# A change to a kernel

A Trainium2 kernel in Tile. Each change is traced through the code before it is run; then its result is given, and at the end why.

## The inputs

From the reference program:

~~~python
D_MODEL = 1024
BATCH = 1
SEQ = 256
DEPTH = 2
GRID_W = 64
CTX_LEN = 256
HEAD_DIM = 64
ATTN_WIDTH = D_MODEL // 2
N_HEADS = ATTN_WIDTH // HEAD_DIM
KV_HEADS = N_HEADS // 4
Q_PER_KV = N_HEADS // KV_HEADS
KV_WIDTH = KV_HEADS * HEAD_DIM
WINDOW = 128
ATTN_BLOCK = WINDOW
ATTN_SCALE = HEAD_DIM ** -0.5
ROPE_BASE = 10000.0
ROPE_PAIRS = HEAD_DIM // 4
SSM_WIDTH = D_MODEL // 4
SSM_GROUP = 16
SSM_GROUPS = SSM_WIDTH // SSM_GROUP
SSM_STATE = 64
LOG_DT_MIN = math.log(1e-3)
LOG_DT_MAX = math.log(1e-1)
CONV_WIDTH = D_MODEL // 4
CONV_K = 3
MIX_WIDTH = ATTN_WIDTH + SSM_WIDTH + CONV_WIDTH
Q_END = ATTN_WIDTH
K_END = Q_END + KV_WIDTH
V_END = K_END + KV_WIDTH
U_END = V_END + SSM_WIDTH
GB_END = U_END + CONV_WIDTH
GC_END = GB_END + CONV_WIDTH
IN_COLS = GC_END + CONV_WIDTH
SPLITS = (Q_END, K_END, V_END, U_END, GB_END, GC_END)
D_FF = ((8 * D_MODEL // 3 + 127) // 128) * 128
MACARON = 0.5
N_MOD = 9
EPS = 1e-6
NEG_INF = -1e30
~~~

The reference program's inputs, by name, type and shape:

~~~text
x: float32 [1, 256, 1024]
c: float32 [1, 1024]
ctx: float32 [1, 256, 1024]
c_ctx: float32 [1024]
w_ada: float32 [2, 1024, 9216]
b_ada: float32 [2, 9216]
norm_pre: float32 [2, 3, 1024]
norm_post: float32 [2, 3, 1024]
ffn_w_gate: float32 [2, 2, 1024, 2816]
ffn_w_up: float32 [2, 2, 1024, 2816]
ffn_w_down: float32 [2, 2, 2816, 1024]
w_in: float32 [2, 1024, 1792]
w_out: float32 [2, 1024, 1024]
attn_sink: float32 [2, 8]
ssm_lambda_re: float32 [2, 2, 16, 64]
ssm_lambda_im: float32 [2, 2, 16, 64]
ssm_log_step: float32 [2, 2, 16]
ssm_b_re: float32 [2, 2, 16, 64, 16]
ssm_b_im: float32 [2, 2, 16, 64, 16]
ssm_c_re: float32 [2, 2, 16, 16, 64]
ssm_c_im: float32 [2, 2, 16, 16, 64]
ssm_d: float32 [2, 256]
ssm_w_glu: float32 [2, 256, 256]
ssm_b_glu: float32 [2, 256]
conv_w: float32 [2, 3, 256]
~~~

## The kernel

This version passes the check below. Parts that the changes do not touch are left out, as marked.

~~~python
import math
from contextlib import ExitStack, contextmanager
import concourse.bass as bass
import concourse.tile as tile
from concourse import mybir
from concourse._compat import with_exitstack
F32 = mybir.dt.float32
F32R = mybir.dt.float32r
BF16 = mybir.dt.bfloat16
I32 = mybir.dt.int32
AF = mybir.ActivationFunctionType
OP = mybir.AluOpType
AX = mybir.AxisListType
PSUM = bass.MemoryType.PSUM
ENG = mybir.EngineType
NOSYNC = mybir.DependencyInfo(mybir.DependencyClass.NoSync, mybir.DependencyReason.DATA)
DRAM = bass.MemoryType.DRAM
D = 1024
KD = 8
NF = 22
NL = 2
SEQ = 256
CTX = 256
T = 512
EPS = 1e-6
SCALE = 64 ** -0.5
CH = 8
FGROUPS = (tuple(range(0, 5)), tuple(range(5, 10)), tuple(range(10, 15)), tuple(range(15, 22)))
RF = -27.0 / 1024
MAGIC_ROUND = 12582912.0
RAW = 4
WB = 6
FIRST = 3
SKEW_IN = 4
SLOTS = 39
ORDERED = (ENG.DVE, ENG.Activation, ENG.Pool, ENG.SP)
PO = (0, 1)
PI = (0, 1)
IP = ((), ())
KPAIRS = ((4, 5), (0, 1), (2, 6), (7, 3))
LP = (0, 1)
LT = 4
QSPLIT = (True, False)
PROG = (
    "q1 t10 u t10 U v t8 s0 t12 t8 t9 q0 q3 t11 k t12 s1 S2 w2 t9 t13 t11 t13 o0 S0 S5 T2 b0 q2 o1 V2 T5 w1 S1 b1 "
    "T0 w0 V5 S8 V0 T1 S11 e000 e050 e040 S3 T8 e210 e250 e100 e150 e140 V1 e110 e010 V8 w3 g S4 T11 e220 e120 e260 "
    "e060 e020 e340 e320 e160 e360 e270 e070 e170 w4 T3 V11 w5 T4 e370 e350 e300 e200 e130 e030 y10 e400 e240 y00 "
    "e330 S6 e310 e440 e470 e430 e410 e420 e450 V3 y30 e460 S7 e230 e550 y20 e500 T6 w7 e570 w6 e510 y40 e630 e660 "
    "e750 e540 e520 S10 e720 e740 e650 T7 e560 e760 e770 e700 S9 V6 e640 e730 e620 V4 e741 e610 e600 e771 e711 T9 "
    "e710 e670 e530 e611 y50 e751 V7 T10 e721 e361 y60 e621 e541 e701 y70 e651 e761 x0 z W1 V10 V9 e551 e601 e671 z "
    "e571 e631 e521 e731 e511 e561 e461 e661 e371 e641 e421 e201 y61 e241 W0 e341 e411 e531 e441 e301 e221 e431 "
    "e401 e451 e311 e471 e501 e331 z e131 e321 e121 e351 e251 e271 y71 e231 e261 e001 e211 y41 y51 z e161 e011 e151 "
    "e101 y31 e171 y21 e111 e141 y11 e021 e051 e071 e031 e041 e061 y01 x1",
    "t10 t8 S0 u t10 U S1 s0 r r t9 r r t8 r t12 v t12 t9 T0 S3 s1 S2 t11 T1 t11 V0 t13 t13 r r S4 r o0 S5 T2 S6 V1 "
    "o1 b0 r T4 V2 T3 V4 r b1 T5 S7 V5 r V3 T6 e001 e105 r e104 e011 e004 e100 r T7 e005 e002 e014 e101 e000 e012 g "
    "V7 r V6 e016 e006 e013 e017 e007 e015 e003 e107 e010 x0 e115 e102 e103 e114 e106 e112 e111 e117 e116 e113 e110 "
    "x1",
)
QP = ()
LPF = 4
TORD = (ENG.Activation, ENG.DVE)
UD = ((1, 0),)
UP = (1, 3, 5, 7)
KORD = (0, 4, 1, 5, 2, 6, 3, 7)
DTA = (5.93, 7.0, 6.64)
YB = (2.2, 2.43, 9.63)
YP = (45.0, 8.0, 4.12, 5.43, 8.37, 8.88, 12.75)
YS = ((6.42, 1.34, 4.28, 18.82, 6.31, 3.09, 0.29, 3.43, 7.65), (6.0, 2.0, 4.0, 16.0, 16.0, 4.0, 2.0, 4.0, 8.0))
YA = (1.0, 5.0, 0.1)
ND = 3
NDL = 2
FD = 1
class Trunk:
    def __init__(self, ctx, tc, a, out):
        self.tc, self.nc, self.a, self.out = tc, tc.nc, a, out
        self.n = 0
        self.streams = []
        self.pause = False
        P = lambda name, bufs, **k: ctx.enter_context(tc.tile_pool(name=name, bufs=bufs, **k))
        self.const = P("const", 1)
        self.slots = P("slots", SLOTS)
        self.small = P("small", 2)
        self.wpool = P("w", WB)
        self.mm = P("mm", 6, space=PSUM)
        self.ms = P("ms", 2, space=PSUM)
        self.dram = P("dram", 1, space=DRAM)
    def nm(self, s):
        self.n += 1
        return f"{s}_{self.n}"
    def slot(self, s="s", dt=F32, shape=(128, 512)):
        return self.slots.tile(list(shape), dt, name=self.nm(s), tag="s")
    def ps(self, s="p"):
        return self.mm.tile([128, 512], F32, name=self.nm(s), tag="mm")
    def pm(self, s="m"):
        return self.ms.tile([128, 512], F32, name=self.nm(s), tag="ms")
    def cst(self, name, shape, dt=F32):
        return self.const.tile(list(shape), dt, name=name)
    def tiny(self, s, w, dt=F32):
        return self.small.tile([128, w], dt, name=self.nm(s), tag=f"t_{s}_{w}_{dt}")
    def carve(self, s, w, dt=F32):
        if not self.scratch:
            t = self.slot("scr")
            self.scratch = [t[:, i * w:(i + 1) * w] for i in range(512 // w)]
        t = self.scratch.pop()
        return t if dt == F32 else t.bitcast(dt)
    def wraw(self, src, cols=1024):
        w = self.wpool.tile([128, 1024], F32, name=self.nm("wr"), tag="wr", bufs=RAW)
        self.nc.sync.dma_start(w[:, :cols], src)
        return w
    def wsplit(self, src, cols=1024, pool=False):
        nc = self.nc
        w = self.wraw(src, cols)
        h = self.wpool.tile([128, 1024], F32R, name=self.nm("wh"), tag="wh")
        nc.scalar.activation(h[:, :cols], w[:, :cols], AF.Copy)
        lo = self.wpool.tile([128, 1024], F32R, name=self.nm("wl"), tag="wl")
        eng = nc.gpsimd if pool else nc.vector
        eng.tensor_tensor(lo[:, :cols], w[:, :cols], h.bitcast(F32)[:, :cols], op=OP.subtract)
        return h, lo
    def split(self, x, lo, hi, pool=False):
        nc = self.nc
        xh = self.slot("xh", F32R)
        nc.scalar.activation(xh[:, lo:hi], x[:, lo:hi], AF.Copy)
        xl = self.slot("xl", F32R)
        (nc.gpsimd if pool else nc.vector).tensor_tensor(xl[:, lo:hi], x[:, lo:hi], xh.bitcast(F32)[:, lo:hi], op=OP.subtract)
        return xh, xl
    def mm3(self, p, w, acts, lo, hi, ks=None, start=True, stop=True, o=None):
        nc = self.nc
        o = lo if o is None else o
        po = p[:, o:o + hi - lo]
        wh, wl = w
        last = len(acts) - 1
        for i, (xh, xl) in enumerate(acts):
            k = ks[i] if ks else i
            c = slice(k * 128, k * 128 + 128)
            mm = lambda a_, x_, st, sp: nc.tensor.matmul(po, a_[:, c], x_[:, lo:hi], start=st, stop=sp,
                                                         skip_group_check=True)
            mm(wh, xh, start and i == 0, False)
            mm(wh, xl, False, False)
            mm(wl, xh, False, stop and i == last)
            self.tick(3 * (hi - lo) / 2370)
    def side(self, *gens, low=False):
        q = [list(gens), 0.0, 0.0, low]
        self.streams.append(q)
        return q
    def advance(self, q):
        while q[0]:
            try:
                q[2] = next(q[0][0])
                q[1] = 0.0
                return
            except StopIteration:
                q[0].pop(0)
        if q in self.streams:
            self.streams.remove(q)
    def tick(self, dt):
        for q in list(self.streams):
            if self.pause and q[3]:
                continue
            q[1] += dt
            if q[1] >= q[2]:
                self.advance(q)
    def drain(self, q):
        while q[0]:
            self.advance(q)
    def setup(self):
        nc, a = self.nc, self.a
        self.x = self.cst("x", [128, KD, T])
        self.ident = self.cst("ident", [128, 128])
        self.cv = self.cst("cv", [128, KD, 2])
        self.vec = self.cst("vec", [128, NL, 6, KD])
        self.bada = self.cst("bada", [128, NL, 9, KD])
        nc.gpsimd.dma_start(self.vec, a["vec"])
        nc.gpsimd.dma_start(self.bada, a["b_ada"])
        nc.scalar.dma_start(self.cv, a["cvecT"])
        nc.scalar.dma_start(self.ident, a["k_ident"])
        for d in range(0, KD, 2):
            nc.sync.dma_start(self.x[:, d:d + 2], a["xT"][:, d:d + 2])
        self.xall = self.x
        self.x = [self.x[:, d] for d in range(KD)]
        self.sb = self.cst("sb", [128, 2, D])
        self.junk = self.cst("junk", [128, D], BF16)
        self.W, self.V, self.M, self.R = {}, {}, {}, {}
        self.tpr = self.cst("tpr", [128, 80])
        self.ones = self.cst("ones", [128, 128])
        nc.vector.memset(self.ones, 1.0)
        self.identb = self.cst("identb", [128, 128], BF16)
        self.mod = [self.cst(f"mod{l}", [128, 9, KD, 2]) for l in range(NL)]
        self.gs = [[self.cst(f"gs{l}{s}", [128, KD, 2]) for s in range(3)] for l in range(NL)]
        self.pv = [[self.cst(f"pv{l}{s}", [128, KD, 2]) for s in range(3)] for l in range(NL)]
        self.spans = [(0, CTX, 0), (CTX, T, 1)]
    def setup2(self):
        nc, a = self.nc, self.a
        self.ropec = self.cst("ropec", [128, 2, 256])
        nc.sync.dma_start(self.ropec, a["k_rope"])
        tri = self.slot("tri")[:, :256].rearrange("p (i c) -> p i c", i=2)
        nc.sync.dma_start(tri, a["k_tri"])
        self.misc = self.cst("misc", [128, NL, 24])
        nc.sync.dma_start(self.misc, a["misc"])
        self.par = self.cst("par", [128, 3, NL * 16])
        nc.sync.dma_start(self.par, a["ssm_par"])
        self.ssmd = self.cst("ssmd", [128, NL, 4])
        nc.sync.dma_start(self.ssmd, a["ssm_d"])
        self.mask16 = self.cst("mask16", [128, 16])
        nc.sync.dma_start(self.mask16, a["k_mask16"])
        self.ij = self.cst("ij", [64, 128])
        nc.sync.dma_start(self.ij, a["k_ij"])
        self.trib = self.cst("trib", [128, 2, 128], BF16)
        nc.vector.tensor_copy(self.trib, tri)
        bg = self.misc[:, :, 16:18]
        nc.vector.tensor_scalar(bg, bg, 0.5, None, op0=OP.mult)
    def conditioning(self):
        for s in range(2):
            self.nc.sync.dma_start(self.sb[:, s], self.a["cvec"][s:s + 1, :].to_broadcast([128, D]))
            self.nc.scalar.activation(self.sb[:, s], self.sb[:, s], AF.Silu)
    def ada_dot(self, w, l, m, b, s):
        self.nc.vector.scalar_tensor_tensor(self.junk, w, 1.0, self.sb[:, s], op0=OP.mult, op1=OP.mult,
                                            accum_out=self.mod[l][:, m, b, s:s + 1])
    def ada_end(self, l, m, bs, src=None):
        nc = self.nc
        n = bs.stop - bs.start
        s_ = m // 3
        mod = self.mod[l][:, m, bs]
        col = lambda x: x[:, bs, None].to_broadcast([128, n, 2])
        o = self.gs[l][s_][:, bs] if m % 3 == 1 else mod
        mod = mod if src is None else src
        if n == 1 and m % 3 == 1:
            nc.vector.tensor_scalar(o[:, 0], mod[:, 0], self.bada[:, l, m, bs], self.vec[:, l, s_, bs], op0=OP.add,
                                    op1=OP.mult)
            return
        nc.vector.tensor_tensor(o, mod, col(self.bada[:, l, m]), op=OP.add)
# ... lines 231 to 236 left out
    def ada(self, l, m, dt):
        first = 1 if l == NL - 1 and m >= 5 else 0
        if first:
            self.nc.gpsimd.memset(self.mod[l][:, m], 0.0)
        for b in range(KD):
            w = self.wraw(self.a["w_ada"][l, m, b])
            for s in range(first, 2):
                self.ada_dot(w, l, m, b, s)
            yield dt
        self.ada_end(l, m, slice(0, KD))
        yield 0.1
    def rstd_bcast(self, parts, lo, hi):
# ... lines 249 to 288 left out
        yield YB[1]
        rb = self.pm("rb")
        for c in range(0, hi - lo, 256):
            nc.tensor.matmul(rb[:, c:c + 256], self.ones, dg[:, c:c + 256], start=True, stop=True)
        return rb, (p[:, 256:], rb[:, 256:])
    def colsum(self, p, t, lo, hi, first, last):
        p = p or self.pm("ss")
        for b in range((hi - lo) // 128):
            self.nc.tensor.matmul(p[:, b:b + 1], t[:, lo + b * 128:lo + (b + 1) * 128], self.ones[:, 0:1],
                                  start=first and b == 0, stop=last, skip_group_check=True)
        return p
    def square_acc(self, acc, src, n, lo, hi, last, sq):
        nc = self.nc
        if n == 0:
            nc.scalar.activation(acc[:, lo:hi], src[:, lo:hi], AF.Square)
        elif n == KD - 1:
            nc.scalar.activation(last[:, lo:hi], src[:, lo:hi], AF.Square)
        else:
            nc.scalar.activation(sq, src[:, lo:hi], AF.Square)
            nc.vector.tensor_tensor(acc[:, lo:hi], acc[:, lo:hi], sq, op=OP.add)
    def pre(self, H, l, s_, span, parts):
        nc = self.nc
        lo, hi, s = span
        rb, sc = yield from self.rstd_bcast(parts, lo, hi)
        for d in range(KD):
            xh, xl = H[d]
            t, b = sc[d % 2], self.mod[l][:, 3 * s_, d, s:s + 1]
            nc.vector.scalar_tensor_tensor(t, self.x[d][:, lo:hi], self.gs[l][s_][:, d, s:s + 1], rb[:, :hi - lo],
                                           op0=OP.mult, op1=OP.mult)
            nc.scalar.activation(xh[:, lo:hi], t, AF.Identity, bias=b)
            nc.vector.scalar_tensor_tensor(xl[:, lo:hi], t, b, xh.bitcast(F32)[:, lo:hi], op0=OP.add, op1=OP.subtract)
    def newH(self):
        return [(self.slot("hh", F32R), self.slot("hl", F32R)) for _ in range(KD)]
# ... lines 322 to 350 left out
    def rows(self):
        nc = self.nc
        l = NL - 1
        for i in range(2):
            p = self.pm("pr")
            nc.tensor.matmul(p[:KD, :128], self.pv[l][i + 1][:, :, 1], self.ident, start=True, stop=True)
            t = self.slots.tile([128, 512], F32, name=self.nm("bt"), tag="bt", bufs=2)[:KD, :128]
            nc.scalar.activation(t, p[:KD, :128], AF.Copy)
            dr = self.dram.tile([KD, 128], F32, name=self.nm("pvr"))
# ... lines 360 to 363 left out
        for t in range(2):
            self.xr.append([])
            for h in range(2):
                p = self.pm("pxr")
                for d in range(4):
                    c = CTX + t * 128
# ... lines 370 to 379 left out
    def tail(self, t, y, i, U=None):
# ... lines 381 to 408 left out
        for h in range(2):
            p = self.pm("ph")
            for d in range(4):
                nc.tensor.transpose(p[:, d * 128:d * 128 + 128], xn[h][:, d * 128:d * 128 + 128], self.ident)
# ... lines 413 to 419 left out
    def mmr(self, p, act, w, t, o, start, stop):
        c = slice(CTX + t * 128, CTX + t * 128 + 128)
        (xh, xl), (wh, wl) = act, w
        mm = lambda x_, a_, st, sp: self.nc.tensor.matmul(p, x_[:, c], a_[:, o:o + 512], start=st, stop=sp,
                                                          skip_group_check=True)
        mm(xh, wh, start, False)
        mm(xl, wh, False, False)
        mm(xh, wl, False, stop)
    def ffn_last(self, U, pend):
# ... lines 429 to 432 left out
        def glu(f, p):
            G[f] = self.slot("xh", F32R), self.slot("xl", F32R)
            gh, gl = G[f]
            g = self.slot("g")[:, lo:]
            u = p[:, 256:]
            nc.scalar.activation(g, p[:, :256], AF.Silu)
            nc.vector.tensor_tensor(u, g, u, op=OP.mult)
            nc.scalar.activation(gh[:, lo:], u, AF.Copy)
            nc.vector.tensor_tensor(gl[:, lo:], u, gh.bitcast(F32)[:, lo:], op=OP.subtract)
        def weights(f):
            return [self.wsplit(a["wgu"][l, 1, i, f], pool=i in LP or f < LPF) for i in range(2)]
        def down(f, t, h):
            if not y:
                y.extend([self.ps("yr") for _ in range(2)] for _ in range(2))
            if f not in wd:
                wd[f] = self.wsplit(a["wdr"][f], pool=2 in LP)
            self.mmr(y[t][h], G[f], wd[f], t, h * 512, f == 0, f == NF - 1)
        W = []
        for f in range(2):
            for i, tag in enumerate(("wh", "wl")):
                w = self.wpool.tile([128, 1024], F32, name=self.nm("wf"), tag=tag)
                nc.sync.dma_start(w, a["wgu"][l, 1, i, f])
                W.append(w)
        ps = [self.ps("pgu") for _ in range(2)]
        for t, q in enumerate(pend):
            if t == 0:
# ... lines 459 to 463 left out
            for n, k in enumerate(KORD):
                for i, w in enumerate(W):
                    o = i % 2 * 256 + t * 128
                    nc.tensor.matmul(ps[i // 2][:, o:o + 128], w[:, k * 128:k * 128 + 128],
                                     U[k][:, t * 128:t * 128 + 128], start=t + n + i % 2 == 0, stop=n == KD - 1,
                                     skip_group_check=True)
        H = self.newH()
# ... lines 471 to 474 left out
        for f in range(2):
            glu(f, ps[f])
        for f in range(2, NF):
            ws = weights(f)
            p = (self.ps, self.pm)[f % 2]("pgu")
            for h, w in enumerate(ws):
                self.mm3(p, w, H, lo, T, None, h == 0, True, h * 256)
# ... lines 482 to 492 left out
    def skewed(self, units, H, pend, done):
        W = {}
        for i, (span, q) in enumerate(pend):
# ... lines 496 to 501 left out
            for n in first:
                if n not in have:
                    W[n] = units[n][0]()
            ps = [self.ps("sk") for _ in first]
            for k in range(KD):
                for n, p in zip(first, ps):
                    for h, w in enumerate(W[n]):
                        self.mm3(p, w, [H[k]], lo, hi, [k], k == 0 and h == 0, k == KD - 1, h * 256)
            for n, p in zip(first, ps):
                done(n, p, span)
            for n in use[2:]:
                if n not in have:
                    W[n] = units[n][0]()
                p = self.ps("sk")
                for h, w in enumerate(W[n]):
                    self.mm3(p, w, H, lo, hi, None, h == 0, True, h * 256)
                done(n, p, span)
    def ffn(self, l, j, H, pend, nxt, order=None):
# ... lines 520 to 523 left out
        for gi, fs in enumerate(FGROUPS):
            G = {}
            def glu(f, pg, pu, lo, hi, late=False):
                if f not in G:
                    G[f] = self.slot("xh", F32R), self.slot("xl", F32R)
                gh, gl = G[f]
                g = (self.own("tbb1") if late else self.slot("g"))[:, lo:hi]
                nc.scalar.activation(g, pg, AF.Silu)
                nc.vector.tensor_tensor(pu, g, pu, op=OP.mult)
                nc.scalar.activation(gh[:, lo:hi], pu, AF.Copy)
                nc.vector.tensor_tensor(gl[:, lo:hi], pu, gh.bitcast(F32)[:, lo:hi], op=OP.subtract)
            def weights(f, pool=True):
                return [self.wsplit(a["wgu"][l, j, i, f], pool=pool and i in PI) for i in range(2)]
            def gate_up(f, ws, lo, hi, late=False):
                ps = [self.ps("pgu") for _ in range(2)]
                for p, w in zip(ps, ws):
                    self.mm3(p, w, H, lo, hi)
                glu(f, ps[0][:, lo:hi], ps[1][:, lo:hi], lo, hi, late)
            rest = fs
            if gi == 0 and not isinstance(pend, list):
                rest = fs[FIRST:]
                new = lambda s: self.wpool.tile([128, 1024], F32R, name=self.nm(s), tag=s)
                ws = [((new("wh"), new("wl")), a["wgu"][l, j, i, f]) for f in fs[:FIRST] for i in range(2)]
                with self.in_order(*ORDERED):
                    for k, hook in enumerate(pend(H, ws)):
                        if k == 0:
                            held = [self.ps("pgu") for _ in ws]
                        for n, (p, w) in enumerate(zip(held, ws)):
                            self.mm3(p, w[0], [H[k]], 0, T, [k], k == 0, k == KD - 1)
# ... lines 553 to 571 left out
            def evac(d, lo, hi, c=0):
                if gi == 0:
                    nc.scalar.activation(y[d][:, lo:hi], pd[d][:, lo:hi], AF.Copy)
                else:
                    nc.vector.tensor_tensor(y[d][:, lo:hi], y[d][:, lo:hi], pd[d][:, lo:hi], op=OP.add)
                if lastg:
                    self.square_acc(yacc, y[d], c, lo, hi, ysq, pd[d][:, lo:hi])
            def down(d):
                return self.wsplit(a["wd"][2 * l + j, d, :, fs[0] * 128:(fs[-1] + 1) * 128], n * 128,
                                   pool=lastg and d % 2 in PO)
            def downs(ds, lo, hi):
                for ks in (range(n - 1), range(n - 1, n)):
                    for d in ds:
                        if not ks.start:
                            if d not in wd:
                                wd[d] = down(d)
                            pd[d] = self.ps("pd")
                        self.mm3(pd[d], wd[d], acts[ks.start:ks.stop], lo, hi, ks, ks.start == 0, ks.stop == n)
            if not lastg:
# ... lines 591 to 618 left out
    def own(self, tag, bufs=1):
        return self.slots.tile([128, 512], F32, name=self.nm(tag), tag=tag, bufs=bufs)
# ... lines 621 to 643 left out
    def ssm_params(self):
# ... lines 645 to 650 left out
        self.dexp(dt, ls, w)
        yield YP[0]
        z = self.carve("z", w)
        v.tensor_tensor(z, lr, dt, op=OP.mult)
        mag = self.carve("mag", w)
        self.dexp(mag, z, w)
        yield YP[1]
        th = self.carve("th", w)
        v.tensor_tensor(th, li, dt, op=OP.mult)
        n = self.carve("tn", w)
        v.tensor_scalar(n, th, 1.0 / (2 * math.pi), MAGIC_ROUND, op0=OP.mult, op1=OP.add)
        v.tensor_scalar(n, n, -MAGIC_ROUND, None, op0=OP.add)
        c1, c2 = 6.28125, 0.001934051513671875
        c3 = 2 * math.pi - c1 - c2
        for c in (c1, c2, c3):
            v.scalar_tensor_tensor(th, n, -c, th, op0=OP.mult, op1=OP.add)
        v.tensor_scalar(th, th, -3.1415925, 3.1415925, op0=OP.max, op1=OP.min)
        yield YP[2]
        pw = self.wpool.tile([128, 1024], F32, name=self.nm("pw"), tag="wr", bufs=RAW)[:, :2 * 9 * w]
        pw = pw.rearrange("p (i k w) -> p i k w", i=2, k=9)
        self.un = self.cst("un", [128, 2, w])
        co, si = self.un[:, 0], self.un[:, 1]
        nc.scalar.activation(si, th, AF.Sin)
        nc.scalar.activation(co, th, AF.Sin, scale=0.5)
        v.tensor_tensor(co, co, co, op=OP.mult)
        v.tensor_scalar(co, co, -2.0, 1.0, op0=OP.mult, op1=OP.add)
        v.memset(pw[:, 0, 0], 1.0)
        v.memset(pw[:, 1, 0], 0.0)
        v.tensor_tensor(pw[:, 0, 1], mag, co, op=OP.mult)
        v.tensor_tensor(pw[:, 1, 1], mag, si, op=OP.mult)
        ar, ai = pw[:, 0, 1], pw[:, 1, 1]
        den = self.carve("den", w)
        t = self.carve("t1", w)
        v.tensor_tensor(den, lr, lr, op=OP.mult)
        v.tensor_tensor(t, li, li, op=OP.mult)
        v.tensor_tensor(den, den, t, op=OP.add)
        v.reciprocal(den, den)
        a1 = self.carve("a1", w)
        v.tensor_scalar(a1, ar, -1.0, None, op0=OP.add)
        self.gg = self.cst("gg", [128, 2, w])
        yield YP[3]
        for i, (p, q, o) in enumerate((((a1, lr), (ai, li), OP.add), ((ai, lr), (a1, li), OP.subtract))):
            v.tensor_tensor(self.gg[:, i], p[0], p[1], op=OP.mult)
            v.tensor_tensor(t, q[0], q[1], op=OP.mult)
            v.tensor_tensor(self.gg[:, i], self.gg[:, i], t, op=o)
            v.tensor_tensor(self.gg[:, i], self.gg[:, i], den, op=OP.mult)
        for b, n_ in ((1, 1), (2, 2), (4, 4)):
            shp = [128, n_, w]
            self.cmul(pw[:, 0, b + 1:b + 1 + n_], pw[:, 1, b + 1:b + 1 + n_], pw[:, 0, 1:1 + n_], pw[:, 1, 1:1 + n_],
                      pw[:, 0, b:b + 1].to_broadcast(shp), pw[:, 1, b:b + 1].to_broadcast(shp), n_ * w)
        yield YP[4]
        pws = [self.slot("pws") for _ in range(2)]
        pwB, pwC = (t.rearrange("p (i k w) -> p i k w", i=2, k=8) for t in pws)
        f, r = slice(0, 64), slice(64, 128)
        for i in range(2):
            back = pw[f, i, 7::-1]
            v.tensor_tensor(pwB[f, i], back, back, op=OP.max)
            v.tensor_copy(pwB[r, i], pw[r, i, 0:8])
            v.tensor_copy(pwC[f, i], pw[f, i, 1:9])
            back = pw[r, i, 8:0:-1]
            v.tensor_tensor(pwC[r, i], back, back, op=OP.max)
        self.pw = [self.dram.tile([128, 512], F32, name=self.nm("pw")) for _ in range(2)]
        for t, o in zip(pws, self.pw):
            nc.sync.dma_start(o, t)
        yield YP[5]
        self.m8 = self.cst("m8", [128, w])
        v.tensor_tensor(self.m8, mag, mag, op=OP.mult)
        for _ in range(2):
            v.tensor_tensor(self.m8, self.m8, self.m8, op=OP.mult)
        u8 = self.un
        for _ in range(3):
            o = self.slot("u8")[:, :2 * w].rearrange("p (i w) -> p i w", i=2)
            self.cmul(o[:, 0], o[:, 1], u8[:, 0], u8[:, 1], u8[:, 0], u8[:, 1], w)
            u8 = o
        self.u8 = self.cst("u8c", [128, 2, w])
        v.tensor_copy(self.u8, u8)
        yield YP[6]
    def cmul(self, orr, oi, ar, ai, br, bi, n, eng=None):
        nc = self.nc
        v = eng or nc.vector
        t = self.slot("cm")[:, :2 * n]
        def like(x):
            if len(x.shape) == 3:
                return x.rearrange("p (a b) -> p a b", a=orr.shape[1])
            return x
        t0, t1 = like(t[:, :n]), like(t[:, n:])
        v.tensor_tensor(t0, ar, br, op=OP.mult)
        v.tensor_tensor(t1, ai, bi, op=OP.mult)
        v.tensor_tensor(orr, t0, t1, op=OP.subtract)
        v.tensor_tensor(t0, ar, bi, op=OP.mult)
        v.tensor_tensor(t1, ai, br, op=OP.mult)
        v.tensor_tensor(oi, t0, t1, op=OP.add)
    def ssm_tables(self, l):
        nc, a, g = self.nc, self.a, self.nc.gpsimd
        dr = lambda s, n=1024: self.dram.tile([128, n], F32, name=self.nm(s))
        tb = self.own
        for gh in range(2):
            self.M[l, gh] = dr("M")
            for i in range(2):
                self.W[l, gh, i], self.V[l, gh, i] = dr("W"), dr("V")
            for i in range(3):
                self.R[l, gh, i] = dr("R", 512)
        src = [self.slot("ts") for _ in range(3)]
        nc.sync.dma_start(src[0], a["ssm_b"][l])
        nc.sync.dma_start(src[1], a["ssm_c"][l])
        for t in range(2):
            nc.sync.dma_start(src[2].rearrange("p (t i w) -> p t i w", t=2, i=16)[:, t],
                              self.pw[t].rearrange("p (i w) -> p i w", i=16)[:, :, l * 16:l * 16 + 16])
        par = [self.gg[:, :, l * 16:l * 16 + 16], self.u8[:, :, l * 16:l * 16 + 16], self.m8[:, l * 16:l * 16 + 16]]
        yield YS[l][0]
        b, c, pws, pr = tb("tvv", 2), tb("tc"), tb("tpw"), self.tpr
        for s_, d_ in zip(src, (b, c, pws)):
            p = self.pm("tp")
            nc.tensor.matmul(p, self.ident, s_, start=True, stop=True)
            if d_ is c:
                nc.scalar.activation(d_[:, :256], p[:, :256], AF.Copy)
                nc.scalar.activation(d_[:, 256:], p[:, 256:], AF.Copy, scale=-1.0)
            else:
                nc.scalar.activation(d_, p, AF.Copy)
            yield YS[l][1]
        p = self.pm("tp")
        for s_, o, n in zip(par, (0, 32, 64), (32, 32, 16)):
            nc.tensor.matmul(p[:, o:o + n], self.ident, s_, start=o == 0, stop=True, skip_group_check=True)
        nc.scalar.activation(pr, p[:, :80], AF.Copy)
        yield YS[l][2]
        gg_, u8_ = (pr[:, o:o + 32].rearrange("p (i g) -> p i g", i=2) for o in (0, 32))
        m8_ = pr[:, 64:80]
        bv = b.rearrange("p (i g h) -> p i g h", i=2, g=16)
        cv = c.rearrange("p (i g h) -> p i g h", i=2, g=16)
        pws = pws.rearrange("p (t i w) -> p t i w", t=2, i=16)
        pwB, pwC = (pws[:, t].rearrange("p (i k) w -> p i k w", i=2) for t in range(2))
        bb = [tb(f"tbb{i}") for i in range(2)]
        bbv = [z.rearrange("p (g h) -> p g h", g=16) for z in bb]
        t = tb("tt")
        tv = t.rearrange("p (i g h) -> p i g h", i=2, g=16)
        gg = [gg_[:, i, :, None].to_broadcast([128, 16, 16]) for i in range(2)]
        for i, (x, y, o) in enumerate(((0, 1, OP.subtract), (1, 0, OP.add))):
            g.tensor_tensor(tv[:, 0], gg[0], bv[:, x], op=OP.mult)
            g.tensor_tensor(tv[:, 1], gg[1], bv[:, y], op=OP.mult)
            g.memset(bb[i], 0.0)
            g.tensor_tensor(bbv[i][:, :, :16], tv[:, 0], tv[:, 1], op=o)
        yield YS[l][3]
        zd = self.dram.tile([256, 240], F32, name=self.nm("Z"))
        for gq in range(4):
            gs = slice(4 * gq, 4 * gq + 4)
            ws = slice(4 * gq, 4 * gq + 4)
            VV = []
            for ri in range(2):
                made = []
                for pw, src, plus in ((pwB, [z[:, gs, None, :16] for z in bbv], ri == 1),
                                      (pwC, [cv[:, i, gs, None, :] for i in range(2)], ri == 0)):
                    t = [tb("tt"), tb("tx", 2) if plus == (ri == 1) else tb("tvv", 2)]
                    tv = [z.rearrange("p (g k h) -> p g k h", g=4, k=8) for z in t]
                    for i in range(2):
                        g.tensor_tensor(tv[i], pw[:, i, :, ws, None].rearrange("p k g o -> p g k o")
                                        .to_broadcast([128, 4, 8, 16]),
                                        src[ri if i == 0 else 1 - ri].to_broadcast([128, 4, 8, 16]), op=OP.mult)
                    g.tensor_tensor(t[1], t[0], t[1], op=OP.add if plus else OP.subtract)
                    made.append(t[1])
                x, vv = made
                VV.append(vv)
                yield YS[l][4]
                pt = self.pm("wt")
                for k in range(4):
                    nc.tensor.transpose(pt[:, k * 128:(k + 1) * 128], x[:, k * 128:(k + 1) * 128], self.ident)
                w = tb("tw")
                nc.scalar.activation(w, pt, AF.Copy)
                o = slice((gq % 2) * 512, (gq % 2) * 512 + 512)
                nc.sync.dma_start(self.W[l, gq // 2, ri][:, o], w)
                nc.sync.dma_start(self.V[l, gq // 2, ri][:, o], vv)
            yield YS[l][5]
            kp = [self.pm("kp") for _ in range(2)]
            for d in range(2):
                hf = slice(64 * d, 64 * d + 64)
                for ri in range(2):
                    for lag0 in range(2):
                        for i in range(4):
                            pr = slice(32 * i, 32 * i + 32)
                            if lag0:
                                v, o = cv[hf, ri, 4 * gq + i], kp[d][pr, 112 * d:112 * d + 16]
                            else:
                                v = VV[ri][hf, i * 128 + 16 * d:i * 128 + 16 * d + 112]
                                o = kp[d][pr, 16 - 16 * d:128 - 16 * d]
                            nc.tensor.matmul(o, bbv[ri][hf, 4 * gq + i], v, start=ri == 0 and not lag0,
                                             stop=ri == 1, skip_group_check=True, tile_position=(64 * d, 32 * i))
            z = tb("tz")
            nc.scalar.activation(z[:, 0:128], kp[1][:, 0:128], AF.Copy)
            nc.scalar.activation(z[:, 128:240], kp[0][:, 16:128], AF.Copy)
            nc.vector.tensor_tensor(z[:, 112:128], z[:, 112:128], kp[0][:, 0:16], op=OP.add)
            nc.vector.scalar_tensor_tensor(z[:, 112:128], self.mask16, self.ssmd[:, l, gq:gq + 1], z[:, 112:128],
                                           op0=OP.mult, op1=OP.add)
            for i in range(4):
                r0 = (4 * gq + i) * 16
                nc.sync.dma_start(zd[r0:r0 + 16], z[32 * i:32 * i + 16, :240])
            yield YS[l][6]
        zv = zd.rearrange("(g h) c -> h g c", h=16)
        for gh in range(2):
            for j in range(CH):
                nc.sync.dma_start(self.M[l, gh][16 * j:16 * j + 16].rearrange("h (g c) -> h g c", g=8),
                                  zv[:, 8 * gh:8 * gh + 8, (7 - j) * 16:(7 - j) * 16 + 128])
        yield YS[l][7]
        for gh in range(2):
            c0 = gh * 8
            ro = [tb("tx", 2), tb("tx", 2), tb("tw")]
            rv = [r.rearrange("p (g s) -> p g s", g=8) for r in ro]
            g.memset(rv[0][:, :, 0:1], 1.0)
            g.memset(rv[1][:, :, 0:1], 0.0)
            g.tensor_copy(rv[2], m8_[:, c0:c0 + 8, None].to_broadcast([128, 8, 64]))
            g.memset(rv[2][:, :, 0:1], 0.0)
            u = u8_[:, :, c0:c0 + 8]
            t = tb("tt")
            n = 1
            while n < 64:
                ub = [u[:, i, :, None].to_broadcast([128, 8, n]) for i in range(2)]
                t0 = t[:, :8 * n].rearrange("p (g s) -> p g s", g=8)
                t1 = t[:, 256:256 + 8 * n].rearrange("p (g s) -> p g s", g=8)
                for i, (x, y, o) in enumerate(((0, 1, OP.subtract), (1, 0, OP.add))):
                    g.tensor_tensor(t0, rv[0][:, :, :n], ub[x], op=OP.mult)
                    g.tensor_tensor(t1, rv[1][:, :, :n], ub[y], op=OP.mult)
                    g.tensor_tensor(rv[i][:, :, n:2 * n], t0, t1, op=o)
                n *= 2
                if n < 64:
                    u2 = self.tiny("rotu", 16).rearrange("p (i g) -> p i g", i=2)
                    tt = self.tiny("rott", 16).rearrange("p (i g) -> p i g", i=2)
                    for i, (x, y, o) in enumerate(((0, 1, OP.subtract), (1, 0, OP.add))):
                        g.tensor_tensor(tt[:, 0], u[:, 0], u[:, x], op=OP.mult)
                        g.tensor_tensor(tt[:, 1], u[:, 1], u[:, y], op=OP.mult)
                        g.tensor_tensor(u2[:, i], tt[:, 0], tt[:, 1], op=o)
                    u = u2
            for i in range(3):
                nc.sync.dma_start(self.R[l, gh, i], ro[i])
            yield YS[l][8]
    def ssm_chunks1(self, u):
        nc = self.nc
        ut = []
        for half in range(2):
            t = self.wpool.tile([128, 1024], F32, name=self.nm("ut"), tag="wr", bufs=RAW)
            for jh in range(2):
                p = self.ps("ut") if half else self.pm("ut")
                for j in range(4):
                    nc.tensor.transpose(p[:64, j * 128:(j + 1) * 128],
                                        u[half].rearrange("p (c j) -> p c j", j=CH)[:, :, 4 * jh + j], self.ident)
                o = t.rearrange("p (g j h) -> p j g h", g=8, j=CH)[:64, 4 * jh:4 * jh + 4]
                pv = p.rearrange("p (j g h) -> p j g h", j=4, g=8)[:64]
                if jh:
                    nc.vector.tensor_copy(o, pv)
                else:
                    nc.scalar.activation(o, pv, AF.Copy)
            ut.append(t)
        return ut
    def ssm_chunks2(self, ut):
        nc = self.nc
        U = []
        for gq in range(4):
            p = self.ps("pU")
            for i in range(4):
                k = (gq % 2) * 4 + i
                nc.tensor.matmul(p[:, i * 128:(i + 1) * 128], ut[gq // 2][:64, k * 128:(k + 1) * 128], self.ij,
                                 start=True, stop=True, skip_group_check=True)
            x = self.slot("U")
            if gq % 2:
                nc.vector.tensor_copy(x, p)
            else:
                nc.scalar.activation(x, p, AF.Copy)
            U += [x[:, i * 128:(i + 1) * 128] for i in range(4)]
        return U
    def ssm_states(self, l, gh, U):
        nc = self.nc
        v = nc.vector
        E = []
        for ri in range(2):
            w = self.wraw(self.W[l, gh, ri])
            p = self.ps("pe")
            for i in range(8):
                for d in range(2):
                    hf = slice(64 * d, 64 * d + 64)
                    nc.tensor.matmul(p[hf, i * 64:(i + 1) * 64], w[:, i * 128 + 64 * d:i * 128 + 64 * d + 64],
                                     U[8 * gh + i][:, 64 * d:64 * d + 64], start=True, stop=True,
                                     skip_group_check=True, tile_position=(0, 64 * d))
            e = self.own("tx", 2)
            nc.scalar.activation(e, p, AF.Copy)
            E.append(e)
        R = []
        for i in range(3):
            r = self.own("tvv", 2) if i < 2 else self.own("tt")
            nc.sync.dma_start(r, self.R[l, gh, i])
            R.append(r)
        co, si, rho = R
        tt = [self.own("tw"), self.own("tz")]
        X = [self.own("tc"), self.own("tpw")]
        for i, (s0, s1, o) in enumerate(((0, 1, OP.add), (1, 0, OP.subtract))):
            v.tensor_tensor(tt[0], E[s0], co, op=OP.mult)
            nc.gpsimd.tensor_tensor(tt[1], E[s1], si, op=OP.mult)
            v.tensor_tensor(X[i], tt[0], tt[1], op=o)
        Y = [self.own(f"tbb{i}") for i in range(2)]
        for i in range(2):
            v.tensor_tensor_scan(Y[i], rho, X[i], 0.0, op0=OP.mult, op1=OP.add)
        S = [self.slot("S") for _ in range(2)]
        z = lambda x: x.rearrange("p (g c) -> p g c", c=64)
        f, r = slice(0, 64), slice(64, 128)
        for i, (s0, s1, o) in enumerate(((0, 1, OP.subtract), (1, 0, OP.add))):
            v.tensor_tensor(tt[0], Y[s0], co, op=OP.mult)
            nc.gpsimd.tensor_tensor(tt[1], Y[s1], si, op=OP.mult)
            s, t0, t1 = z(S[i]), z(tt[0]), z(tt[1])
            v.memset(s[f, :, 0:1], 0.0)
            v.memset(s[r, :, 31:32], 0.0)
            v.tensor_tensor(s[f, :, 1:64], t0[f, :, 0:63], t1[f, :, 0:63], op=o)
            v.tensor_tensor(s[r, :, 30::-1], t0[r, :, 0:31], t1[r, :, 0:31], op=o)
            v.tensor_tensor(s[r, :, 63:31:-1], t0[r, :, 31:63], t1[r, :, 31:63], op=o)
        return S
    def ssm_out(self, l, gh, U, S, lo):
        nc = self.nc
        cl = lo // CH
        n = 64 - cl
        m = self.wraw(self.M[l, gh])
        vt = [self.wraw(self.V[l, gh, ri]) for ri in range(2)]
        yt = self.wpool.tile([128, 1024], F32, name=self.nm("yt"), tag="wr", bufs=RAW)
        ng, r = 128 // n, 8 * n // 128
        p = self.ps("py")
        for k in range(r):
            for i in range(3):
                for q in range(ng):
                    g = q * r + k
                    u = S[i - 1][:, g * 64 + cl:g * 64 + 64] if i else U[8 * gh + g][:, cl:64]
                    nc.tensor.matmul(p[n * q:n * q + n, k * 128:k * 128 + 128], u,
                                     (vt[i - 1] if i else m)[:, g * 128:g * 128 + 128], start=i == 0, stop=i == 2,
                                     skip_group_check=True, tile_position=(0, n * q))
        o = yt[:, :128 * r].rearrange("p (j g h) -> p g j h", j=CH, g=r)
        pv = p[:, :128 * r].rearrange("p (g j h) -> p g j h", g=r, j=CH)
        nc.scalar.activation(o[:, :r // 2], pv[:, :r // 2], AF.Copy)
        nc.vector.tensor_copy(o[:, r // 2:], pv[:, r // 2:])
        return yt
    def ssm_back(self, yt, lo):
        nc = self.nc
        cl = lo // CH
        n = 64 - cl
        p = self.ps("pyt")
        pv = p.rearrange("p (c j) -> p c j", j=CH)
        for j in range(CH):
# ... lines 990 to 1001 left out
    def ssm_glu(self, l, G, cat, lo):
# ... lines 1003 to 1005 left out
        for half in range(2):
            p = self.ps("pglu")
            for k in range(2):
                nc.tensor.matmul(p[:, lo:], wg[:, k * 256 + half * 128:k * 256 + half * 128 + 128], G[k],
# ... lines 1010 to 1017 left out
    def attn_s(self, l, i, q, k, qt):
        nc = self.nc
        S = [self.ps("S") for _ in range(2)]
# ... lines 1021 to 1052 left out
        for ab in range(2):
            P = self.slot("P")
# ... lines 1055 to 1068 left out
    def attn_t(self, Pm, qt):
        nc = self.nc
        PT = []
        for ab in range(2):
            pt = self.pm("pt")
            for j in range(4):
                o = j if qt is not None else 2 * (j % 2) + j // 2
# ... lines 1076 to 1083 left out
    def attn_pv(self, PT, vt, cat, i, qt):
        nc = self.nc
        O = self.ps("O")
# ... lines 1087 to 1097 left out
    def mixer(self, l, H, pend, newH):
        nc, a = self.nc, self.a
        last = l == NL - 1
        both = self.spans
        lo = CTX if last else 0
        ev, cat = {}, {}
        def evac(t, p, lo, hi=T):
            if t not in ev:
                ev[t] = self.slot("wi")
            nc.scalar.activation(ev[t][:, lo:hi], p, AF.Copy)
        def rope(t):
            s = ev[t]
            sw = self.slot("sw")
            mask = [(i + 16) % 32 for i in range(32)]
            nc.vector.stream_shuffle(sw[:, 256:], s[:, 256:], mask)
            nc.gpsimd.tensor_tensor(sw[:, 256:], sw[:, 256:], self.ropec[:, 1], op=OP.mult)
            nc.gpsimd.tensor_tensor(s[:, 256:], s[:, 256:], self.ropec[:, 0], op=OP.mult)
            nc.gpsimd.tensor_tensor(s[:, 256:], s[:, 256:], sw[:, 256:], op=OP.add)
        pi = {}
        def tile_in(t):
            if t not in pi:
                pi[t] = self.ps("pw"), self.wsplit(a["w_in"][l, t], pool=t in IP[last])
                self.mm3(pi[t][0], pi[t][1], H[:4], lo, T, range(4), True, False)
                return
            p, w = pi.pop(t)
            self.mm3(p, w, H[4:], lo, T, range(4, 8), False, True)
            evac(t, p[:, lo:], lo)
            if t >= 12:
                conv(t - 12)
# ... lines 1127 to 1141 left out
        def done(n, p, span):
            for h in range(2):
                t = 2 * n + h
                evac(t, p[:, h * 256:h * 256 + 256], span[0], span[1])
                if span[2] == 1 and (t == 2 or t >= 4):
                    rope(t)
# ... lines 1148 to 1150 left out
        def vtok():
            pv = self.pm("pvt")
            for tt in range(4):
                nc.tensor.transpose(pv[:, tt * 128:(tt + 1) * 128], ev[3][:, tt * 128:(tt + 1) * 128], self.ident)
            nc.scalar.activation(vt, pv, AF.Copy)
# ... lines 1156 to 1162 left out
        def weight(d):
            wo[d] = self.wsplit(a["w_out"][l, d], pool=True)
        def part(d, k, s):
            lo, hi, _ = both[s]
            p, done = po.setdefault((d, s), ([], []))
            if not p:
                p.append(self.ps("po"))
            self.mm3(p[0], wo[d], [cat[k]], lo, hi, [k], not done, len(done) == KD - 1)
            done.append(k)
        def oevac(d, s):
            lo, hi, _ = both[s]
            p = po.pop((d, s))[0][0][:, lo:hi]
            nc.scalar.activation(y[d][:, lo:hi], p, AF.Copy)
            self.square_acc(yacc, y[d], len(ny[s]), lo, hi, ysq, p)
            ny[s].append(d)
        def bound(s):
            if not out:
                H2.extend(newH())
            g = self.boundary(y, (yacc, ysq), l, 1, both[s], (H2, l, 2))
            out.append((both[s], self.side(g) if s else [[g], 0.0, 0.0, False]))
            self.advance(out[s][1])
        qs, ks = {}, []
        def qsplit(i):
            qs[i] = self.split(ev[4 + i], lo, T, pool=i in QP)
        def ksplit():
            ks.extend(self.split(ev[2], 0, T))
        wr, yr, us, q = {}, {}, [], []
        def rows_out(t, h, k):
            i = [k in z for z in KPAIRS].index(True)
            if (h, i) not in wr:
                wr[h, i] = self.wsplit(a["w_outr"][h, i], pool=True)
            p, done = yr.setdefault((t, h), ([], []))
            if not p:
                p.append(self.ps("yr"))
            self.mmr(p[0], cat[k], wr[h, i], t, KPAIRS[i].index(k) * 512, not done, len(done) == KD - 1)
            done.append(k)
        def halves():
            return [us[d // 2][:, d % 2 * 256:d % 2 * 256 + 256] for d in range(KD)]
        def tail(t):
            if not us:
                us.extend(self.slot("u") for _ in range(KD // 2))
            q.append(self.tail(t, [yr[t, h][0][0] for h in range(2)], 0, halves()))
            for _ in range(2 - t):
                next(q[t])
        rows = self.rows() if last else None
        units = [(i, qt) for i in range(4) for qt in ((0, 1) if last else (0, 1, None))]
        P, PT = {}, {}
        def attn_s(n):
            i, qt = units[n]
            if not QSPLIT[last]:
                qs[i] = ev[4 + i],
            P[n] = self.attn_s(l, i, qs[i], ks if QSPLIT[last] else (ev[2],), qt)
        def early_out(n):
            if last:
                rows_out(n // 100, n // 10 % 10, n % 10)
            else:
                part(n // 100, n // 10 % 10, n % 10)
        steps = dict(
# ... lines 1221 to 1226 left out
            T=lambda n: PT.update({n: self.attn_t(P.pop(n), units[n][1])}),
            V=lambda n: self.attn_pv(PT.pop(n), vt, cat, *units[n]))
# ... lines 1229 to 1232 left out
    def in_order(self, *engines):
        ins = self.nc.cur_bb.bb.instructions
        last = ins[-1]
        yield
        prev = {}
        for i in ins[next(k for k in reversed(range(len(ins))) if ins[k] is last) + 1:]:
            if i.engine in engines:
                if i.engine in prev:
                    self.tc.add_manual_dep(i, prev[i.engine], NOSYNC, reason="in_order")
                prev[i.engine] = i.name
    def first(self, H, ws):
# ... lines 1244 to 1252 left out
        def row(d, *ms):
            if d not in rows:
                rows[d] = self.ps("ad") if d < 2 else self.pm("ad")
            for m in ms or range(2):
                w = self.wraw(a["w_ada0"][d, m])
                for k in range(KD):
                    g = slice(k % 4 * 32, k % 4 * 32 + 32)
                    nc.tensor.matmul(rows[d][g, m * 128:m * 128 + 128], cv[:, k], w[:, k * 128:k * 128 + 128],
                                     start=k < 4, stop=k >= 4, skip_group_check=True, tile_position=(0, k % 4 * 32))
# ... lines 1262 to 1271 left out
        def copy(d):
            t = self.own("tx", 2)[:, :256]
            nc.scalar.activation(t, rows[d][:, :256], AF.Copy)
            rows[d] = rows[d], t
        def weights(lo, hi):
            for (h, l_), src in ws:
                w = self.slot("wr0")[:, :hi - lo]
                nc.sync.dma_start(w, src[:, lo:hi])
                nc.scalar.activation(h[:, lo:hi], w, AF.Copy)
                nc.gpsimd.tensor_tensor(l_[:, lo:hi], w, h.bitcast(F32)[:, lo:hi], op=OP.subtract)
        def norm(d):
            xn[d] = self.own(("tw", "tz", "tc")[d % 3])
            for lo, hi in ((0, CTX), (CTX, T)) if d == 0 else ((0, T),):
                nc.vector.tensor_tensor(xn[d][:, lo:hi], self.x[d][:, lo:hi], rb[:, lo:hi], op=OP.mult)
        def sums(d):
            p, t = rows.pop(d)
            o = p[:, None, 256:260]
            for m in range(2):
                nc.tensor.matmul(o[:, 0, 2 * m:2 * m + 2], t[:, m * 128:m * 128 + 128], sel, start=True, stop=True,
                                 skip_group_check=True)
            for m in (1, 0):
                self.ada_end(0, m, slice(d, d + 1), o[:, :, 2 * m:2 * m + 2])
        def out(d):
            xh, xl = H[d]
            h = self.slot("h32")
            for lo, hi, s in self.spans:
                g, b = g0[:, d, s:s + 1], sh[:, 0, d, s:s + 1]
                nc.scalar.activation(xh[:, lo:hi], xn[d][:, lo:hi], AF.Identity, bias=b, scale=g)
                nc.vector.tensor_scalar(h[:, lo:hi], xn[d][:, lo:hi], g, b, op0=OP.mult, op1=OP.add)
            nc.vector.tensor_tensor(xl, h, xh.bitcast(F32), op=OP.subtract)
# ... lines 1302 to 1334 left out
    def run(self):
        self.setup()
        H = self.newH()
        pend = self.first
        self.pause = True
        for l in range(NL):
            last = l == NL - 1
            if l == 0:
                bg = [self.side(*[self.ada(0, m, DTA[0]) for m in (2, 3, 4, 5, 6, 7)], low=True),
                      self.side(self.ssm_params(), self.ssm_tables(0), low=True)]
            else:
                bg = [self.side(*[self.ada(1, m, DTA[2]) for m in (3, 4, 5, 6, 7, 8)], low=True)]
            H2, pend = self.ffn(l, 0, H, pend, (l, 1), self.spans[::-1] if last else None)
            for q in bg:
# ... lines 1349 to 1352 left out
            else:
                bg = [self.side(self.ada(0, 8, DTA[1]), *[self.ada(1, m, DTA[1]) for m in (0, 1, 2)], low=True),
                      self.side(self.ssm_tables(1), low=True)]
                H, pend = self.ffn(l, 1, H3, pend, (1, 0))
# ... lines 1357 to 1359 left out
def trunk_kernel(ctx: ExitStack, tc: tile.TileContext, a, out):
    ctx.enter_context(tc.manual_schedule(engines={mybir.EngineType.PE}))
    Trunk(ctx, tc, a, out).run()
def _pack(i):
# ... lines 1364 to 1386 left out
    at = w[:, :512].reshape(NL, 2, 4, 64, D).transpose(0, 2, 1, 3, 4).reshape(NL, 512, D)
# ... lines 1388 to 1407 left out
    o["k_mask16"] = f(np.tile(np.eye(32, 16, dtype=np.float32), (4, 1)))
# ... lines 1409 to 1424 left out
def build(arrays):
    import concourse.bacc as _bacc
    nc = _bacc.Bacc("TRN2", target_bir_lowering=False, num_devices=1)
    a = {k: nc.dram_tensor(f"in_{k}_dram", v.shape, mybir.dt.from_np(v.dtype), kind="ExternalInput").ap()
         for k, v in arrays.items()}
    out = nc.dram_tensor("out_0_dram", (2, 128, D), F32, kind="ExternalOutput").ap()
    with tile.TileContext(nc, schedule_with_timeline_sim=True) as tc:
        trunk_kernel(tc, a, out)
    return nc
def kernel(**inputs):
    import numpy as _np
    from concourse.bass_utils import run_bass_kernel_spmd as _run
    arrays = _pack(inputs)
    nc = build(arrays)
    r = _run(nc, [{f"in_{k}_dram": v for k, v in arrays.items()}], core_ids=[0])
    got = r.results[0]["out_0_dram"]
    return _np.ascontiguousarray(_np.asarray(got).reshape(1, SEQ, D))
~~~

## The check

Each version is built for the chip and then run in the instruction-level simulator with its race detector on. The run must end, and the outputs must be finite and agree with the reference within bounds. A version can fail by a data race, a semaphore race, a deadlock, NaN or inf, wrong values, a read of memory that it has not written, or a refusal by the build. The simulator fills memory that was never written with NaN and refuses most reads of bytes that still belong to an earlier tile. Tile gives a tile its slot at its first write; tiles of one tag take their slots in the order in which the code first writes them, while other ready work may be reordered; a deadlock over slots is found when the kernel is built.

## Change 1, to the kernel above

~~~diff
--- before.py
+++ after.py
@@ -62,7 +62,7 @@
 UD = ((1, 0),)
 UP = (1, 3, 5, 7)
 KORD = (0, 4, 1, 5, 2, 6, 3, 7)
-DTA = (5.93, 7.0, 6.64)
+DTA = (5.1, 7.0, 6.64)
 YB = (2.2, 2.43, 9.63)
 YP = (45.0, 8.0, 4.12, 5.43, 8.37, 8.88, 12.75)
 YS = ((6.42, 1.34, 4.28, 18.82, 6.31, 3.09, 0.29, 3.43, 7.65), (6.0, 2.0, 4.0, 16.0, 16.0, 4.0, 2.0, 4.0, 8.0))
@@ -813,13 +813,14 @@
                 pt = self.pm("wt")
                 for k in range(4):
                     nc.tensor.transpose(pt[:, k * 128:(k + 1) * 128], x[:, k * 128:(k + 1) * 128], self.ident)
-                w = tb("tw")
+                w = tb("tws", 2)
                 nc.scalar.activation(w, pt, AF.Copy)
                 o = slice((gq % 2) * 512, (gq % 2) * 512 + 512)
                 nc.sync.dma_start(self.W[l, gq // 2, ri][:, o], w)
                 nc.sync.dma_start(self.V[l, gq // 2, ri][:, o], vv)
             yield YS[l][5]
-            kp = [self.pm("kp") for _ in range(2)]
+            kp = self.pm("kp")
+            kp = kp[:, :128], kp[:, 256:384]
             for d in range(2):
                 hf = slice(64 * d, 64 * d + 64)
                 for ri in range(2):
~~~

### Trace

1. The hunks, in order.
- `DTA[0]` goes from 5.93 to 5.1: the pacing of the layer 0 `ada` side stream (tag `wr`, `bufs=RAW`, `self.mod[0]`).
- `w = tb("tws", 2)`: the evacuation tile of `pt` moves from tag `tw` (1 slot) to a new SBUF tag `tws` with 2 slots.
- `kp` becomes one PSUM tile of tag `ms`, viewed as columns 0:128 and 256:384, in place of two tiles.

2. Geometry of the new `kp`. `pm` allocates `[128, 512]` F32, 2048 bytes a partition, which is one bank. `kp[0]` is bytes 0 to 511 and `kp[1]` is bytes 1024 to 1535 of that same bank. The largest index used is `128 - 16 * d` = 128 and `112 * d + 16` = 128, so both views stay in bounds.

3. The matmul loop for `gq = 0`, with `tile_position=(64 * d, 32 * i)` and `start=ri == 0 and not lag0`.
- d=0, ri=0, lag0=0, i=0..3: `kp[0][pr, 16:128]`, start true, partitions 0-31, 32-63, 64-95, 96-127, row position 0.
- d=0, ri=0, lag0=1: `kp[0][pr, 0:16]`, start false, bits clear, overwrite.
- d=0, ri=1: both ranges accumulate. The 16th matmul writes quadrant 3, columns 0:16.
- d=1, ri=0, lag0=0, i=0..3: `kp[1][pr, 0:112]`, tile columns 256:368, start true, row position 64, quadrants 0 to 3 again.
- d=1 goes on to tile columns 368:384, then accumulates for ri=1.
The same 32 matmuls repeat for gq = 1, 2, 3 and for l = 1.

4. Does the second `start=True` damage the d=0 sums? The Trainium skill, "PSUM — Partial Sum Buffer", states that a first matmul clears the written-bits, not the data, over the bank and the quadrants it writes. `for d in range(2):` is the outermost loop, so every d=0 accumulation is issued before the first d=1 start, and no later matmul targets `kp[0]`. The skill page also states that matmuls start and complete in program order. Columns 0:128 keep their values, and the accumulation logic holds.

5. Do the two halves collide in the bank? `hf = slice(64 * d, 64 * d + 64)` gives K = 64, so d=0 and d=1 are different row tiles of one tiling mode. The Trainium skill, "TensorE: Matmul & The Clock Gate", states that matmuls in distinct row groups run concurrently, starting a few nanoseconds apart. Program order of completion therefore does not keep their writes apart in time. The PSUM page adds that different row tiles may not access one bank at once, that software must synchronise them, and that such writes to one bank and quadrant raise a collision at four or more fp32 columns.

6. The boundary by hand. The last four d=0 matmuls write quadrants 0, 1, 2, 3 with 16 columns each, from row tile 0. The next four, d=1, write quadrants 0, 1, 2, 3 with 112 columns each, from row tile 64. Matmul 17 shares bank and quadrant 0 with matmul 13, and matmul 20 shares quadrant 3 with matmul 16. What stands between them? Their bytes are disjoint, so no data dependency joins them, and Tile gives two TensorE instructions queue order only. A wait for operands does not help: `bbv[ri]`, `VV[ri]` and `cv` are whole-tile products of other engines, and such a wait says nothing about completion of matmul 16. Before the change, two live tiles meant two banks, which was the separation. That line is gone, leaving an unordered pair of PSUM writes from two row tiles in one bank, on every `gq`.

7. Readers of `kp`. `nc.scalar.activation(z[:, 0:128], kp[1][:, 0:128], ...)` reads columns 256:384, all written (0:112 and 112:128). `kp[0][:, 16:128]` and `kp[0][:, 0:16]` are written too. ScalarE and VectorE now read one bank, a pair of different engines within one tensor, which Tile serialises. No unwritten read arises here.

8. Tag `tws`. Each tile is written whole by `nc.scalar.activation(w, pt, AF.Copy)` before `dma_start(self.W[...], w)` reads it. Eight tiles a layer alternate over slots 0, 1, each released after its DMA, which waits on nothing later. Tag `tw` remains in use by `ro`, `norm` and `ssm_states`, so SBUF grows by 2 × 2048 = 4096 bytes a partition. The total cannot be formed, since allocations in `mixer`, `first` and `tail` are left out. The visible large terms are `s` 39 × 2 KiB = 78 KiB, `wr`, `wh`, `wl` (4 + 6 + 6) × 4 KiB = 64 KiB, `x` 16 KiB and `sb` 8 KiB, so a refusal for space remains possible but unproven.

9. `DTA[0]`. It changes only how often `tick` advances `ada`. Each step takes one `wr` tile, reads it in `ada_dot` and yields, holding no tile across the yield. `pw` in `ssm_params` holds one of the four `wr` slots across yields, leaving three to rotate. The drain after `for q in bg:` is left out. The `ms` tag needs one slot for `kp` instead of two, which lowers slot pressure.

10. Weighing. The fault that follows from printed lines is the bank shared by row tiles 0 and 64, first met at `gq = 0` of `ssm_tables(0)`. A space refusal from the 4 KiB would come earlier but is only possible. Values stay logically right by step 4, so wrong sums rank lower. The forecast is a PSUM bank conflict between the d=0 and d=1 matmuls, reported as a data race.

Verdict before the run: it fails with a data race (chance of passing: 17 in 100).

### Result

The version failed with a data race.

~~~text
PsumBankConflict: PSUM bank conflict (core 0): PE WRITE(kp_396_2115) and the earlier PE WRITE(kp_396_2115) both use PSUM bank 7, partitions 0-31, and nothing orders them: the earlier instruction is PE instruction #1005 and engine PE is only synchronized with PE instructions through #943. PSUM collision: two Tensor Engine matmuls from different row tiles (stationary operands at SBUF partitions 0 and 64, tiling mode 64x32) write the same PSUM bank quadrant (partitions 0-31 and 0-31) without ordering. The PE array runs different row tiles of one tiling mode concurrently; on trn2 this is NRT error 1004 (PSUM_COLLISION) at 4 or more fp32 columns per matmul and silently wrong sums at 1-2 columns.
Prior Instruction I-2128 :  PE Matmult out=[dt.float32@kp_396_2115_set:[[512, 32], [1, 16]]] in=[dt.float32@tc_311_1691_set+256:[[512, 64], [1, 16]], dt.float32@tbb1_332_1790_set:[[512, 64], [1, 32]]] start_tensor_calc=False stop_tensor_calc=True tile_size=(64, 32) tile_position=(0, 0) 
Current Instruction I-2132 :  PE Matmult out=[dt.float32@kp_396_2115_set+256:[[512, 32], [1, 112]]] in=[dt.float32@tvv_361_1950_set+32784:[[512, 64], [1, 112]], dt.float32@tbb0_331_1789_set+32768:[[512, 64], [1, 32]]] start_tensor_calc=True stop_tensor_calc=False tile_size=(64, 32) tile_position=(64, 0) 
~~~

## Trying a fix

Step 6 found this: I-2128 (PE #1005) is its matmul 16, though named here for partitions 0-31 it is matmul 13, and I-2132 is matmul 17; PE was synchronized only through #943. A ScalarE read of `kp[0]` between the two `d` passes supplies the wait.

~~~diff
--- before.py
+++ after.py
@@ -835,8 +835,9 @@
                             nc.tensor.matmul(o, bbv[ri][hf, 4 * gq + i], v, start=ri == 0 and not lag0,
                                              stop=ri == 1, skip_group_check=True, tile_position=(64 * d, 32 * i))
-            z = tb("tz")
-            nc.scalar.activation(z[:, 0:128], kp[1][:, 0:128], AF.Copy)
-            nc.scalar.activation(z[:, 128:240], kp[0][:, 16:128], AF.Copy)
-            nc.vector.tensor_tensor(z[:, 112:128], z[:, 112:128], kp[0][:, 0:16], op=OP.add)
+                if d == 0:
+                    z = tb("tz")
+                    nc.scalar.activation(z[:, 112:240], kp[0], AF.Copy)
+            nc.scalar.activation(z[:, 0:112], kp[1][:, 0:112], AF.Copy)
+            nc.vector.tensor_tensor(z[:, 112:128], z[:, 112:128], kp[1][:, 112:128], op=OP.add)
             nc.vector.scalar_tensor_tensor(z[:, 112:128], self.mask16, self.ssmd[:, l, gq:gq + 1], z[:, 112:128],
                                            op0=OP.mult, op1=OP.add)
~~~

The read of `kp[0]` waits for all 16 matmuls of `d == 0`; the first `d == 1` write shares its bank and tensor, so Tile makes it wait for that read. Columns 0:240 of `z` stay fully written, and the overlap columns receive the same two addends. Every new wait points backwards in code order, so no deadlock is expected, and no space is added. The remaining risk is a fault elsewhere that the race hid. Chance of passing: 88 in 100.

The patched version passed the check.

The pass confirms that a ScalarE read between the two passes orders the row tiles within one bank. The patched version was not run on a chip. In the cause, "is its matmul 16" is wrong: I-2128 is matmul 13. The patch cures the fault and keeps one `kp` tile, `tws` and the new `DTA[0]`. It gives up any overlap of the `d == 1` matmuls with the `d == 0` ones or their copy.

## Why change 1 failed

The rule comes from the Trainium skill, "PSUM — Partial Sum Buffer": different row tiles must not use one bank at the same time, and software has to order them. The original kernel was protected by two live `pm` tiles in two banks. A chip would likely be harmed by the failing version too (not run): the same page reports error 1004 at four or more fp32 columns, and these matmuls write 16 and 112.

The trace in hindsight. The forecast was right, and step 6 decided it. The result settles the space doubt of step 8, whose total rested on left-out allocations: the build accepted the extra 4096 bytes a partition of `tws`. The patched version keeps `tws` and `DTA[0]` = 5.1, which clears steps 8 and 9 in the simulator; step 9 leaned on the left-out drain. The patched version copies `kp[0]` out before the first `d == 1` start, so the survival of its data in step 4 stays untested. The readers of step 7 passed only in their rearranged form. The message confirms `gq = 0`: `tbb1` starts at offset 0, `tbb0` at 32768 = 64 * 512 and `cv` at 256, its `ri = 1` half, so `4 * gq + i` is 0. It does not name the layer.

To carry over. When a change merges PSUM tiles into column ranges of one bank, check the row part of `tile_position` of every matmul that writes there. Different row tiles of one tiling mode writing the same bank and quadrant need separate banks, or a wait or an explicit drain between them, even on disjoint columns; in Tile, another engine's read of that bank of the tile between the two writes supplies such a wait.
